# A change to a kernel

A Trainium2 kernel in Tile for eight cores. Each change is traced through the code before it is run; then its result is given, and at the end why.

## The inputs

From the reference program:

~~~python
D_MODEL = 1024
BATCH = 1
SEQ = 512
DEPTH = 2
CHUNK = 64
RMS_EPS = 1e-6
S5_WIDTH = 512
S5_GROUP_CH = 16
S5_GROUPS = S5_WIDTH // S5_GROUP_CH
S5_STATE = 64
ML_HEADS = 4
ML_HEAD_DIM = 128
ML_WIDTH = ML_HEADS * ML_HEAD_DIM
ML_CONV = 4
AB_IN = S5_WIDTH + 3 * ML_WIDTH
AB_OUT = S5_WIDTH + ML_WIDTH
SWA_Q_HEADS = 16
SWA_KV_HEADS = 2
SWA_GROUP = SWA_Q_HEADS // SWA_KV_HEADS
SWA_HEAD_DIM = 64
SWA_WINDOW = 128
SWA_WIN_CHUNKS = SWA_WINDOW // CHUNK
SWA_QKV = (SWA_Q_HEADS + 2 * SWA_KV_HEADS) * SWA_HEAD_DIM
N_REL_BUCKETS = 32
REL_MAX_DIST = 128
D_FF = 2816
FFN_CONV = 3
N_EVEN = (DEPTH + 1) // 2
N_ODD = DEPTH // 2
kernel_name = 'hybrid_s5_mlstm_swa_convffn'
~~~

The reference program's inputs, by name, type and shape, before any split over the cores:

~~~text
x: bfloat16 [1, 512, 1024]
rel_bias: bfloat16 [32, 16]
norm_mix_g: bfloat16 [2, 1024]
norm_ffn_g: bfloat16 [2, 1024]
norm_final_g: bfloat16 [1024]
ffn_w_up: bfloat16 [2, 1024, 5632]
ffn_conv_w: bfloat16 [2, 3, 2816]
ffn_conv_b: bfloat16 [2, 2816]
ffn_w_down: bfloat16 [2, 2816, 1024]
ab_w_in: bfloat16 [1, 1024, 2048]
s5_log_dt: bfloat16 [1, 32]
s5_a_re: bfloat16 [1, 32, 64]
s5_a_im: bfloat16 [1, 32, 64]
s5_b_re: bfloat16 [1, 32, 64, 16]
s5_b_im: bfloat16 [1, 32, 64, 16]
s5_c_re: bfloat16 [1, 32, 16, 64]
s5_c_im: bfloat16 [1, 32, 16, 64]
s5_d: bfloat16 [1, 512]
s5_w_glu: bfloat16 [1, 512, 512]
ml_conv_w: bfloat16 [1, 4, 512]
ml_conv_b: bfloat16 [1, 512]
ml_w_q: bfloat16 [1, 4, 128, 128]
ml_w_k: bfloat16 [1, 4, 128, 128]
ml_w_gates: bfloat16 [1, 1536, 8]
ml_b_gates: bfloat16 [1, 8]
ml_norm_g: bfloat16 [1, 512]
ab_w_out: bfloat16 [1, 1024, 1024]
swa_w_qkv: bfloat16 [1, 1024, 1280]
swa_b_qkv: bfloat16 [1, 1280]
swa_sinks: bfloat16 [1, 16]
swa_w_o: bfloat16 [1, 1024, 1024]
~~~

## The kernel

This version passes the check below. Parts that the changes do not touch are left out, as marked.

~~~python
# ... lines 1 to 4 stand in the diff
BF = mybir.dt.bfloat16
HF = mybir.dt.float16
F32 = mybir.dt.float32
I32 = mybir.dt.int32
ACT = mybir.ActivationFunctionType
OP = mybir.AluOpType
AX = mybir.AxisListType
ALL = ("core_a", "core_b", "hbm")
# ... lines 13 to 39 left out
NTAU = 9
NREV = 8
NJ = 65
NN = NTAU + NREV + NJ
def _bucket(rel):
    nb, max_exact = 16, 8
    n = np.abs(rel)
    scaled = np.log(np.maximum(n, 1) / max_exact) / np.log(128 / max_exact) * (nb - max_exact)
# ... lines 48 to 76 stand in the diff
    with (
# ... lines 78 to 81 left out
    ):
        def psum():
            return PS.tile([128, 512], F32, name="ps", tag="ps")
        def psumb(dt=BF):
            return PS.tile([128, 1024], dt, name="psb", tag="ps")
# ... lines 87 to 90 left out
        def prep(shape):
            return WK.tile(shape, F32, name="prep", tag="prep", bufs=4)
# ... lines 93 to 158 stand in the diff
        SP.dma_start(out=WKk[:], in_=ins["ml_w_k"][0, 0])
        wg8 = W.tile([128, 3, 8], BF, name="wg8")
        wg = ins["ml_w_gates"]
# ... lines 162 to 203 stand in the diff
        qib = [[W.tile([128, 8, 256], HF, name=f"QI{i}{h}") for h in range(2)] for i in range(2)]
        XN = [xnb[i % 2] for i in range(NX)]
# ... lines 206 to 208 left out
        GR = [W.tile([16, 256], F32, name=f"GR{h}") for h in range(2)]
        G2 = [W.tile([64, 256], HF, name=f"G2{h}") for h in range(2)]
# ... lines 211 to 228 stand in the diff
        V.memset(onesD[:], 1.0 / 1024)
# ... lines 230 to 233 left out
        hT = [W.tile([128, 8, 32], F32, name=f"hT{h}") for h in range(2)]
        pt = psumb()
        for d in range(8):
            T.transpose(pt[:, d * 64:(d + 1) * 64], xo[:, d * 128:(d + 1) * 128], idb[0:64, 0:64])
# ... lines 238 to 247 stand in the diff
        n_sems = 2 * (2 * NX + 3)
        with tc.collective(replica_groups=GROUPS, shared_outs=shared, sems=n_sems) as cc:
            free = list(cc.sems)
            def exchange(dst, src, dsta, **kw):
                s = free.pop(0)
                inc = cc.remote_dma_broadcast_einops(dst, src, remote_sem=s, **kw)
                cc.wait_inc(s, inc, acquire=[dsta])
            def rsqrt(y, src, eps, n):
# ... lines 256 to 259 left out
                for _ in range(2):
                    V.tensor_tensor(u[:], y, y, op=OP.mult)
                    V.tensor_tensor(u[:], u[:], xh[:], op=OP.mult)
                    V.scalar_tensor_tensor(y, u[:], 1.5, y, op0=OP.subtract, op1=OP.mult)
            def norm_scale(h, gcol, dst):
# ... lines 265 to 271 stand in the diff
                rs = WK.tile([128, 1, 32], F32, name="rs")
                rsqrt(rs[:, 0, :], p[:, 0:32], 1e-6, 32)
                V.tensor_tensor(dst, hg, rs[:].broadcast_to([128, 8, 32]), op=OP.mult)
# ... lines 275 to 286 left out
            def send_partials(i, h, lhs, rhs, nk):
                po = PO[i][h]
                for d2 in range(4):
                    p = psum()
                    for e in range(2):
                        d = 2 * d2 + e
                        for k in range(nk):
                            mm(p[:, e * 256:(e + 1) * 256], lhs(k, d), rhs(k), k == 0, k == nk - 1)
                    src = p[:].rearrange("p (d s t) -> p d s t", d=2, s=8)
                    dst = po[:, :, 2 * d2:2 * d2 + 2, :].rearrange("p s d t -> p d s t")
                    if d2 % 2 == 0:
                        A.copy(dst, src)
                    else:
                        V.tensor_copy(dst, src)
                exchange(QI[i][h][:], po[:].rearrange("p s d t -> p s (d t)"), QI[i][h][:], rearrange="R p S f -> S p R f")
# ... lines 302 to 305 left out
            are = W.tile([128, 4], F32, name="are")
            V.tensor_scalar(are[:], p[:, 0:4], -1e-4, None, op0=OP.min)
            aim = W.tile([128, 4], F32, name="aim")
            V.tensor_copy(aim[:], p[:, 4:8])
            dtt = W.tile([128, 4], F32, name="dtt")
            A.activation(dtt[:], ldt[:], ACT.Exp)
# ... lines 312 to 341 stand in the diff
            t2 = W.tile([128, 4], F32, name="t2")
            rden = W.tile([128, 4], F32, name="rden")
# ... lines 344 to 349 stand in the diff
            V.tensor_tensor(t1[:], nr[:], are[:], op=OP.mult)
            V.tensor_tensor(t2[:], ms[:, :, 1], aim[:], op=OP.mult)
            V.tensor_tensor(t1[:], t1[:], t2[:], op=OP.add)
            V.tensor_tensor(qr[:], t1[:], rden[:], op=OP.mult)
            V.tensor_tensor(t1[:], ms[:, :, 1], are[:], op=OP.mult)
# ... lines 355 to 360 stand in the diff
                return t[:].unsqueeze(2).broadcast_to([128, 4, 16])
            Bc = W.tile([128, 4, 16], F32, name="Bc")
            Bs = W.tile([128, 4, 16], F32, name="Bs")
# ... lines 364 to 366 left out
            V.tensor_tensor(Bc[:], Bc[:], tb[:], op=OP.add)
            V.tensor_tensor(Bs[:], sbB[:], bc16(qr), op=OP.mult)
# ... lines 369 to 379 stand in the diff
                return t[:].unsqueeze(2).broadcast_to([128, 4, n, 16])
# ... lines 381 to 387 stand in the diff
            SM = W.tile([128, 4, 4, 128], BF, name="SM")
# ... lines 389 to 399 stand in the diff
            Cc = W.tile([128, 4, 16], F32, name="Cc")
            Cs = W.tile([128, 4, 16], F32, name="Cs")
# ... lines 402 to 404 left out
            V.tensor_scalar(Cs[:].rearrange("p g c -> p (g c)"), p[:, 64:128], -1.0, None, op0=OP.mult)
            RR = W.tile([128, 4, 9, 16], BF, name="RR")
            RM = W.tile([128, 4, 9, 16], BF, name="RM")
# ... lines 408 to 420 stand in the diff
                mm(pk[:, :, g, :], Bpad[:, g, 64:192], RR[:, g, 1:8:2, :], True, False)
                mm(pk[:, :, g, :], Bpad[:, g, 0:128], RR[:, g, 0:8:2, :], False, True)
# ... lines 423 to 445 stand in the diff
            QT = W.tile([128, 512], HF, name="QT")
            VN = W.tile([128, 4, 128], HF, name="VN")
            OG = W.tile([128, 512], HF, name="OG")
            YY = W.tile([128, 512], HF, name="YY")
            Fb = W.tile([128, 512], F32, name="Fb")
            Mb = W.tile([128, 512], F32, name="Mb")
# ... lines 452 to 457 left out
            def s1(h):
                hs = 256 * h
                pu = psum()
                for d in range(8):
                    mm(pu[:, 0:256].rearrange("p (r t) -> p r t", r=8), WIN[:, d, 0:128], xk(0, h, d), d == 0, d == 7)
                pus = pu[0:64, 0:256].rearrange("p (j s) -> p s j", s=8)
# ... lines 464 to 470 stand in the diff
                A.copy(XMB[:, 3 + hs:3 + hs + 256], px[:, 0:256])
                pv = psum()
# ... lines 473 to 475 left out
                A.copy(vT[:], pv[:, 0:256])
                pc = psum()
# ... lines 478 to 486 stand in the diff
                mm(pq[:, 0:256], WQ[:], xc[:], True, True)
                mm(pq[:, 256:512], WKk[:], xc[:], True, True)
                A.activation(QT[:, hs:hs + 256], pq[:, 0:256], ACT.Copy, scale=0.5)
# ... lines 490 to 500 left out
            def s2(h):
                j0 = 32 * h
                ps = psum()
                for w_, base in ((SL, 0), (SM, 128)):
                    for g in range(4):
                        for i in range(4):
# ... lines 507 to 513 stand in the diff
                for g in range(4):
# ... lines 515 to 521 stand in the diff
                for g in range(4):
                    o = pi[0:32, g * 128:(g + 1) * 128].rearrange("p (t c) -> p t c", t=8)
                    mm(o, zc[:, g, :], RR[:, g, 1:9, :], True, False)
# ... lines 525 to 528 left out
                for n, tau in enumerate((1, 3, 5, 7)):
                    mm(py[0:64, (tau - 1) * 32:256], KP[:, n, :], U2[h][:, 0:(9 - tau) * 32], n == 0, False)
                for t in range(8):
# ... lines 532 to 541 stand in the diff
                hs = 256 * h
                pg = psum()
                mm(pg[:, 256:512], selF, GR[h][:], True, True)
# ... lines 545 to 551 left out
                V.scalar_tensor_tensor(ls[:], f, 0.0, ab[:], op0=OP.min, op1=OP.subtract)
                V.tensor_tensor_scan(Fb[:, hs:hs + 256], onef[:], ls[:], 0.0 if h == 0 else Fb[:, 255:256], op0=OP.mult, op1=OP.add)
                a = tmpf()
# ... lines 555 to 561 stand in the diff
                V.tensor_copy(acol[:, 2 * h:2 * h + 2], pa[:, 0:2])
                pe = psum()
# ... lines 564 to 569 left out
                for t in range(nt):
                    c0 = 128 if t == 2 * h + 1 else 0
                    diag = t >= 2 * h
                    pS = psum()
                    mm(pS[:, c0:256], KT[:, t * 128:(t + 1) * 128], QT[:, hs + c0:hs + 256], True, True)
                    D = tmpf()
                    V.tensor_scalar(D[:, c0:256], Mb[:, hs + c0:hs + 256], acol[:, t:t + 1], 0.0, op0=OP.subtract, op1=OP.max)
# ... lines 577 to 583 stand in the diff
                    for e in range(c0 // 128, 2):
                        mm(pd[:, e:e + 1], Wm[:, e * 128:(e + 1) * 128], ones[:, 0:1], t == 0 and e == 0, t == nt - 1)
                sq = tmpb(BF)
# ... lines 587 to 595 left out
                cf = WK.tile([128, 2], F32, name="cf")
                rsqrt(cf[:], dd[:], 0.0, 2)
# ... lines 598 to 604 stand in the diff
            def s4(h):
                hs = 256 * h
                pz = psum()
# ... lines 608 to 622 stand in the diff
            s4(1)
            _tap(tc, "YY", YY[:])
# ... lines 625 to 637 stand in the diff
                G.memset(GB[0][m][:, 0:2], 0.0)
            def ffn(l, h):
                hs = 256 * h
                xi = 1 + 2 * l
                vs, acts = [], []
# ... lines 643 to 648 left out
                for m in range(3):
# ... lines 650 to 655 left out
                    vs.append(v)
                for m in range(3):
                    n = 128 if m < 2 else 96
# ... lines 659 to 669 stand in the diff
                kn = (128, 128, 96)
                send_partials(xi, h, lambda k, d: WDN[l][0:kn[k], k, d * 128:(d + 1) * 128], lambda k: acts[k][0:kn[k], :], 3)
# ... lines 672 to 679 left out
            HK = W.tile([128, 128], BF, name="HK")
            for e in range(2):
                src = fd[e:e + 1, 0:128]
# ... lines 683 to 689 stand in the diff
            G.tensor_copy(B0[:], B1[:, 0, :])
            G.memset(B0[:, 0:64], -1e30)
            snf = W.tile([128, 1], F32, name="snf")
            G.tensor_copy(snf[:], snk[:])
            AK = W.tile([128, 576], HF, name="AK")
            G.memset(AK[:, 0:64], 0.0)
            AQ = W.tile([128, 512], HF, name="AQ")
            AV = W.tile([128, 8, 64], HF, name="AV")
            AVT = W.tile([64, 576], HF, name="AVT")
            G.memset(AVT[:, 0:64], 0.0)
            def attn(h):
                hs = 256 * h
# ... lines 702 to 716 stand in the diff
                V.tensor_copy(AV[:, 4 * h:4 * h + 4, :], pw[:, 0:256].rearrange("p (c v) -> p c v", c=4))
                pS = psum()
# ... lines 719 to 754 left out
            def final(h):
                xf = WK.tile([128, 8, 32], BF, name="xf")
                norm_scale(h, 32, xf[:])
# ... lines 758 to 764 stand in the diff
                    eng = SP if q % 2 == 0 else A
                    eng.dma_start(out=out[0, 256 * h:256 * h + 256, 256 * q:256 * q + 256].rearrange("(r t) f -> t r f", r=8),
                                  in_=FR[h][32 * q:32 * q + 32, :, :])
# ... lines 768 to 773 stand in the diff
# ... lines 774 to 788 left out
~~~

## The check

Each version is built for the chip and then run in the instruction-level simulator with its race detector on. The run must end, and the outputs must be finite and agree with the reference within bounds. A version can fail by a data race, a semaphore race, a deadlock, NaN or inf, wrong values, a read of memory that it has not written, or a refusal by the build. The simulator fills memory that was never written with NaN and refuses most reads of bytes that still belong to an earlier tile. Tile gives a tile its slot at its first write; tiles of one tag take their slots in the order in which the code first writes them, while other ready work may be reordered; a deadlock over slots is found when the kernel is built. The race detector takes semaphore waits and drains, with what follows from them, as order. Queue order serves between TensorE's matmuls and transposes, except in the row-tile case below; on another engine it does not order a compute instruction's write after an earlier compute instruction's read, whatever the distance. It also counts as data races, when nothing orders them, two engines on one PSUM bank and 32-partition quadrant, reads included; two matmuls from different row tiles of one tiling mode into one bank and quadrant; and two Pool instructions in which different Q7 cores both read or both write the same 16 partitions, the cores being counted from each operand's start partition. A wait on an engine's compute instruction covers its earlier compute instructions. Most reads of SBUF or PSUM bytes last written under another tensor's name are refused, padding included.

## Change 1, to the kernel above

~~~diff
--- before.py
+++ after.py
@@ -1,4 +1,5 @@
 import math
+import ml_dtypes
 import numpy as np
 import concourse.bass as bass
 from concourse import mybir
@@ -48,29 +49,35 @@
     large = np.minimum(max_exact + scaled.astype(np.int32), nb - 1)
     return (rel > 0).astype(np.int32) * nb + np.where(n < max_exact, n, large)
 def _constants():
-    c = np.zeros((128, 5 * 128 + NN + 2), np.float32)
     p = np.arange(128)
+    c = np.zeros((128, 384), np.float32)
     c[:, 0:128] = np.eye(128)
     c[:, 128:256] = (p[None, :] >= p[:, None])
-    c[:16, 256:384] = ((p[:16] % 4) == 0)[:, None]
-    c[:16, 384:512] = ((p[:16] % 4) == 1)[:, None]
-    c[:, 512:640] = ((p[:, None] // 64 == p[None, :] // 64) & (p[:, None] % 64 == 63 - p[None, :] % 64))
+    c[:, 256:384] = ((p[:, None] // 64 == p[None, :] // 64) & (p[:, None] % 64 == 63 - p[None, :] % 64))
     n = np.concatenate([np.arange(9), np.arange(7, -1, -1), 8 * np.arange(65)])
-    c[:, 640:640 + NN] = n[None]
-    c[:64, 640 + NN] = -1.0
-    c[64:, 640 + NN] = 1.0
-    c[:64, 641 + NN] = 0.25
-    c[64:, 641 + NN] = 0.5
+    f = np.zeros((128, NN + 2), np.float32)
+    f[:, 0:NN] = n[None]
+    f[:64, NN] = -1.0
+    f[64:, NN] = 1.0
+    f[:, NN + 1] = 1e-6
+    sel = np.zeros((16, 272), np.float32)
+    for s in range(8):
+        for a in range(2):
+            sel[a * 4 + s // 2, 256 + 2 * s + a] = 0.25
+    sel[:, 0:128] = ((p[:16] % 4) == 0)[:, None]
+    sel[:, 128:256] = ((p[:16] % 4) == 1)[:, None]
     hot = np.zeros((32, 192), np.float32)
     rel = np.arange(191) - 127
     hot[_bucket(rel), np.arange(191)] = 1.0
-    return c, hot
+    return c.astype(ml_dtypes.bfloat16), f, sel, hot
 def kernel(tc, ins, outs):
     nc = tc.nc
     out = outs[0]
     V, A, T, G, SP = nc.vector, nc.scalar, nc.tensor, nc.gpsimd, nc.sync
-    cn, hn = _constants()
+    cn, fn, sn, hn = _constants()
     c_dram = nc.inline_tensor(cn, name="kconst")
+    f_dram = nc.inline_tensor(fn, name="kfloat")
+    s_dram = nc.inline_tensor(sn, name="ksel")
     h_dram = nc.inline_tensor(hn, name="khot")
     pid = SP.partition_id()
     pid = SP.snap(pid, min_val=0, max_val=7)
@@ -93,66 +100,48 @@
         def mm(o, l, r, start, stop):
             T.matmul(o, l, r, start=start, stop=stop)
         xo = W.tile([64, 1024], BF, name="xo")
-        xv = ins["x"]
-        for h in range(2):
-            SP.dma_start(out=xo[32 * h:32 * h + 32, :], in_=xv[0, bass.ds(pid * 32 + 256 * h, 32), :])
-        cst = W.tile([128, 642 + NN], F32, name="cst")
+        xv = ins["x"][0].rearrange("(h t) d -> h t d", h=2)
+        SP.dma_start(out=xo[:], in_=xv[:, bass.ds(pid * 32, 32), :])
+        cst = W.tile([128, 384], BF, name="cst")
         A.dma_start(out=cst[:], in_=c_dram[:, :])
-        rows = W.tile([80, 128], BF, name="rows")
-        V.memset(rows[:], 0.0)
+        rows = W.tile([40, 128], BF, name="rows")
         A.dma_start(out=rows[0:16, :], in_=ins["norm_mix_g"][:, :].rearrange("l (d p) -> (l d) p", p=128))
         A.dma_start(out=rows[16:32, :], in_=ins["norm_ffn_g"][:, :].rearrange("l (d p) -> (l d) p", p=128))
         A.dma_start(out=rows[32:40, :], in_=ins["norm_final_g"][:].rearrange("(d p) -> d p", p=128))
-        WIN = W.tile([128, 8, 384], BF, name="WIN")
-        wi = ins["ab_w_in"][0].rearrange("(d p) c -> p d c", p=128)
-        hd = pid // 2
-        hf = pid % 2
-        SP.dma_start(out=WIN[:, :, 0:64], in_=wi[:, :, bass.ds(pid * 64, 64)])
-        SP.dma_start(out=WIN[:, :, 128:256], in_=wi[:, :, bass.ds(hd * 128 + 512, 128)])
-        SP.dma_start(out=WIN[:, :, 64:128], in_=wi[:, :, bass.ds(pid * 64 + 1536, 64)])
-        SP.dma_start(out=WIN[:, :, 320:384], in_=wi[:, :, bass.ds(pid * 64 + 1024, 64)])
-        SP.dma_start(out=WIN[:, :, 256:320], in_=wi[:, :, bass.ds(hd * 128 - hf * 64 + 1088, 64)])
+        cf32 = W.tile([128, NN + 2], F32, name="cf32")
+        A.dma_start(out=cf32[:], in_=f_dram[:, :])
+        def rep2(ap):
+            return bass.AP(ap.tensor, ap.offset, [[64, 4], [0, 2], [1, 64]])
         r2 = W.tile([8, 128], BF, name="r2")
-        for e in range(2):
-            A.dma_start(out=r2[0:4, 64 * e:64 * e + 64], in_=ins["s5_a_re"][0])
-            A.dma_start(out=r2[4:8, 64 * e:64 * e + 64], in_=ins["s5_a_im"][0])
+        A.dma_start(out=r2[0:4, :].rearrange("g (e s) -> g e s", e=2), in_=rep2(ins["s5_a_re"][0]))
+        A.dma_start(out=r2[4:8, :].rearrange("g (e s) -> g e s", e=2), in_=rep2(ins["s5_a_im"][0]))
         ldt = W.tile([128, 4], BF, name="ldt")
         A.dma_start(out=ldt[:], in_=ins["s5_log_dt"][0:1, :].broadcast_to([128, 4]))
         bA = W.tile([128, 4, 16], BF, name="bA")
         bB = W.tile([128, 4, 16], BF, name="bB")
         bre = ins["s5_b_re"][0].rearrange("g p c -> p g c")
         bim = ins["s5_b_im"][0].rearrange("g p c -> p g c")
-        SP.dma_start(out=bA[0:64], in_=bre)
-        SP.dma_start(out=bA[64:128], in_=bim)
-        SP.dma_start(out=bB[0:64], in_=bim)
-        SP.dma_start(out=bB[64:128], in_=bre)
+        A.dma_start(out=bA[0:64], in_=bre)
+        A.dma_start(out=bA[64:128], in_=bim)
+        WIN = W.tile([128, 8, 384], BF, name="WIN")
+        wi = ins["ab_w_in"][0].rearrange("(d p) c -> p d c", p=128)
+        hd = pid // 2
+        hf = pid % 2
+        SP.dma_start(out=WIN[:, :, 128:256], in_=wi[:, :, bass.ds(hd * 128 + 512, 128)])
+        rows2 = W.tile([7, 128], BF, name="rows2")
+        V.memset(rows2[:], 0.0)
+        SP.dma_start(out=rows2[0:4, :], in_=ins["ml_conv_w"][0])
+        SP.dma_start(out=rows2[4:5, :], in_=ins["ml_conv_b"][:, :])
+        SP.dma_start(out=rows2[5:6, 64:128], in_=ins["ml_norm_g"][:, :])
+        SP.dma_start(out=rows2[6:7, 64:128], in_=ins["s5_d"][:, :])
+        SP.dma_start(out=WIN[:, :, 0:64], in_=wi[:, :, bass.ds(pid * 64, 64)])
+        SP.dma_start(out=WIN[:, :, 64:128], in_=wi[:, :, bass.ds(pid * 64 + 1536, 64)])
+        SP.dma_start(out=WIN[:, :, 320:384], in_=wi[:, :, bass.ds(pid * 64 + 1024, 64)])
+        SP.dma_start(out=WIN[:, :, 256:320], in_=wi[:, :, bass.ds(hd * 128 - hf * 64 + 1088, 64)])
         cA = W.tile([64, 128], BF, name="cA")
         cB = W.tile([64, 128], BF, name="cB")
-        cre = ins["s5_c_re"][0].rearrange("g c p -> (g c) p")
-        cim = ins["s5_c_im"][0].rearrange("g c p -> (g c) p")
-        SP.dma_start(out=cA[:, 0:64], in_=cre)
-        SP.dma_start(out=cA[:, 64:128], in_=cim)
-        SP.dma_start(out=cB[:, 0:64], in_=cim)
-        SP.dma_start(out=cB[:, 64:128], in_=cre)
-        SP.dma_start(out=rows[64:68, :], in_=ins["ml_conv_w"][0])
-        SP.dma_start(out=rows[68:69, :], in_=ins["ml_conv_b"][:, :])
-        SP.dma_start(out=rows[69:70, 64:128], in_=ins["ml_norm_g"][:, :])
-        SP.dma_start(out=rows[72:73, 64:128], in_=ins["s5_d"][:, :])
-        fcw = ins["ffn_conv_w"]
-        fcb = ins["ffn_conv_b"]
-        for l in range(2):
-            for m in range(3):
-                n = 128 if m < 2 else 96
-                SP.dma_start(out=rows[40 + l * 9 + m * 3:43 + l * 9 + m * 3, 0:n], in_=fcw[l, :, m * 128:m * 128 + n])
-        for m in range(3):
-            n = 128 if m < 2 else 96
-            SP.dma_start(out=rows[58 + 2 * m:60 + 2 * m, 0:n], in_=fcb[:, m * 128:m * 128 + n])
-        bq = ins["swa_b_qkv"]
-        SP.dma_start(out=rows[70:71, :], in_=bq[:, bass.ds(pid * 128, 128)])
-        kvh = pid // 4
-        for e in range(2):
-            SP.dma_start(out=rows[71:72, 64 * e:64 * e + 64], in_=bq[:, bass.ds(kvh * 64 + 1024, 64)])
-        SP.dma_start(out=rows[73:74, 0:64], in_=bq[:, bass.ds(kvh * 64 + 1152, 64)])
+        SP.dma_start(out=cA[:, 0:64], in_=ins["s5_c_re"][0].rearrange("g c p -> (g c) p"))
+        SP.dma_start(out=cA[:, 64:128], in_=ins["s5_c_im"][0].rearrange("g c p -> (g c) p"))
         WQ = W.tile([128, 128], BF, name="WQ")
         WKk = W.tile([128, 128], BF, name="WKk")
         SP.dma_start(out=WQ[:], in_=ins["ml_w_q"][0, 0])
@@ -162,42 +151,55 @@
         SP.dma_start(out=wg8[:, 0:2, :], in_=wg[0, 0:256, :].rearrange("(t p) g -> p t g", p=128))
         SP.dma_start(out=wg8[64:128, 2, :], in_=wg[0, bass.ds(hf * 64 + 256, 64), :])
         SP.dma_start(out=wg8[0:64, 2, :], in_=wg[0, bass.ds(320 - hf * 64, 64), :])
-        bg = W.tile([16, 1], BF, name="bg")
-        for s in range(8):
-            SP.dma_start(out=bg[2 * s:2 * s + 2, :], in_=ins["ml_b_gates"][0].rearrange("(a h o) -> h a o", a=2, o=1)[s // 2])
+        bg = W.tile([8, 1], BF, name="bg")
+        SP.dma_start(out=bg[:, :], in_=ins["ml_b_gates"][0].unsqueeze(1))
+        sel = W.tile([16, 272], F32, name="sel")
+        SP.dma_start(out=sel[:], in_=s_dram[:, :])
         WGLU = W.tile([64, 8, 64], BF, name="WGLU")
         SP.dma_start(out=WGLU[:], in_=ins["s5_w_glu"][0].rearrange("(r p) c -> p r c", p=64))
         WOUT = W.tile([128, 1024], BF, name="WOUT")
+        wo2 = ins["ab_w_out"][0].rearrange("(a r) d -> a r d", a=2)
         SP.dma_start(out=WOUT[0:64, :], in_=ins["ab_w_out"][0, bass.ds(pid * 64, 64), :])
         SP.dma_start(out=WOUT[64:128, :], in_=ins["ab_w_out"][0, bass.ds(pid * 64 + 512, 64), :])
-        WUP, WDN = [], []
-        for l in range(2):
-            wu = W.tile([128, 8, 704], BF, name=f"wu{l}")
+        fcr = W.tile([11, 352], BF, name="fcr")
+        V.memset(fcr[:, 0:128], 0.0)
+        WUP = [W.tile([128, 8, 704], BF, name=f"wu{l}") for l in range(2)]
+        WDN = [W.tile([128, 3, 1024], BF, name=f"wd{l}") for l in range(2)]
+        WQKV = W.tile([128, 8, 320], BF, name="WQKV")
+        WO = W.tile([128, 1024], BF, name="WO")
+        hot = W.tile([32, 192], F32, name="hot")
+        rb = W.tile([32, 2], BF, name="rb")
+        snk = W.tile([128, 1], BF, name="snk")
+        kvh = pid // 4
+        def load_up(l):
             src = ins["ffn_w_up"][l].rearrange("(d p) c -> p d c", p=128)
             for d0 in range(0, 8, 4):
-                SP.dma_start(out=wu[:, d0:d0 + 4, 0:352], in_=src[:, d0:d0 + 4, bass.ds(pid * 352, 352)])
-                SP.dma_start(out=wu[:, d0:d0 + 4, 352:704], in_=src[:, d0:d0 + 4, bass.ds(pid * 352 + 2816, 352)])
-            wd = W.tile([128, 3, 1024], BF, name=f"wd{l}")
-            SP.dma_start(out=wd[:, 0:2, :], in_=ins["ffn_w_down"][l, 0:256, :].rearrange("(m p) d -> p m d", p=128))
-            SP.dma_start(out=wd[0:96, 2, :], in_=ins["ffn_w_down"][l, 256:352, :])
-            WUP.append(wu)
-            WDN.append(wd)
-            if l == 0:
-                WQKV = W.tile([128, 8, 320], BF, name="WQKV")
-                src = ins["swa_w_qkv"][0].rearrange("(d p) c -> p d c", p=128)
-                SP.dma_start(out=WQKV[:, :, 0:128], in_=src[:, :, bass.ds(pid * 128, 128)])
-                SP.dma_start(out=WQKV[:, :, 128:192], in_=src[:, :, bass.ds(kvh * 64 + 1024, 64)])
-                SP.dma_start(out=WQKV[:, :, 192:256], in_=src[:, :, bass.ds(kvh * 64 + 1024, 64)])
-                SP.dma_start(out=WQKV[:, :, 256:320], in_=src[:, :, bass.ds(kvh * 64 + 1152, 64)])
-                WO = W.tile([128, 1024], BF, name="WO")
-                SP.dma_start(out=WO[:], in_=ins["swa_w_o"][0])
-                hot = W.tile([32, 192], F32, name="hot")
-                SP.dma_start(out=hot[:], in_=h_dram[:, :])
-                rb = W.tile([32, 2], BF, name="rb")
-                SP.dma_start(out=rb[:], in_=ins["rel_bias"][:, :])
-                snk = W.tile([128, 1], BF, name="snk")
-                for e in range(2):
-                    SP.dma_start(out=snk[64 * e:64 * e + 64, :], in_=ins["swa_sinks"][0:1, e:e + 1].broadcast_to([64, 1]))
+                SP.dma_start(out=WUP[l][:, d0:d0 + 4, 0:352], in_=src[:, d0:d0 + 4, bass.ds(pid * 352, 352)])
+                SP.dma_start(out=WUP[l][:, d0:d0 + 4, 352:704], in_=src[:, d0:d0 + 4, bass.ds(pid * 352 + 2816, 352)])
+        def load_dn(l):
+            SP.dma_start(out=WDN[l][:, 0:2, :], in_=ins["ffn_w_down"][l, 0:256, :].rearrange("(m p) d -> p m d", p=128))
+            SP.dma_start(out=WDN[l][0:96, 2, :], in_=ins["ffn_w_down"][l, 256:352, :])
+        def load_rows3():
+            SP.dma_start(out=fcr[0:6, :], in_=ins["ffn_conv_w"].rearrange("l j c -> (l j) c"))
+            SP.dma_start(out=fcr[6:8, :], in_=ins["ffn_conv_b"][:, :])
+            bq = ins["swa_b_qkv"]
+            SP.dma_start(out=fcr[8:9, 0:128], in_=bq[:, bass.ds(pid * 128, 128)])
+            for e in range(2):
+                SP.dma_start(out=fcr[9:10, 64 * e:64 * e + 64], in_=bq[:, bass.ds(kvh * 64 + 1024, 64)])
+            SP.dma_start(out=fcr[10:11, 0:64], in_=bq[:, bass.ds(kvh * 64 + 1152, 64)])
+        def load_attn():
+            src = ins["swa_w_qkv"][0].rearrange("(d p) c -> p d c", p=128)
+            SP.dma_start(out=WQKV[:, :, 0:128], in_=src[:, :, bass.ds(pid * 128, 128)])
+            SP.dma_start(out=WQKV[:, :, 128:192], in_=src[:, :, bass.ds(kvh * 64 + 1024, 64)])
+            SP.dma_start(out=WQKV[:, :, 192:256], in_=src[:, :, bass.ds(kvh * 64 + 1024, 64)])
+            SP.dma_start(out=WQKV[:, :, 256:320], in_=src[:, :, bass.ds(kvh * 64 + 1152, 64)])
+            SP.dma_start(out=WO[:], in_=ins["swa_w_o"][0])
+            SP.dma_start(out=hot[:], in_=h_dram[:, :])
+            SP.dma_start(out=rb[:], in_=ins["rel_bias"][:, :])
+            for e in range(2):
+                SP.dma_start(out=snk[64 * e:64 * e + 64, :], in_=ins["swa_sinks"][0:1, e:e + 1].broadcast_to([64, 1]))
+        def gate(dst, dep):
+            V.tensor_copy(dst, dep)
         NX = 4
         xnb = [[W.tile([128, 8, 8, 32], HF, name=f"XN{i}{h}") for h in range(2)] for i in range(2)]
         pob = [[W.tile([128, 8, 8, 32], HF, name=f"PO{i}{h}") for h in range(2)] for i in range(1)]
@@ -211,18 +213,17 @@
         GA = [qib[1][h][0:64] for h in range(2)]
         FS = [W.tile([128, 256], BF, name=f"FS{h}") for h in range(2)]
         FR = [xnb[0][h][:].rearrange("p r d t -> p r (d t)").bitcast(BF) for h in range(2)]
-        idb = W.tile([128, 128], BF, name="idb")
-        V.tensor_copy(idb[:], cst[:, 0:128])
+        idb = cst[:, 0:128]
         idh = W.tile([128, 128], HF, name="idh")
-        V.tensor_copy(idh[:], cst[:, 0:128])
-        trib = W.tile([128, 128], HF, name="trib")
-        G.tensor_copy(trib[:], cst[:, 128:256])
-        flipb = W.tile([128, 128], BF, name="flipb")
-        G.tensor_copy(flipb[:], cst[:, 512:640])
-        sgn = cst[:, 640 + NN:641 + NN]
-        scl = cst[:, 641 + NN:642 + NN]
-        selI = cst[0:16, 256:384]
-        selF = cst[0:16, 384:512]
+        V.tensor_copy(idh[:], idb)
+        trib = cst[:, 128:256]
+        flipb = cst[:, 256:384]
+        eyef = W.tile([128, 128], F32, name="eyef")
+        G.tensor_copy(eyef[:], idb)
+        sgn = cf32[:, NN:NN + 1]
+        eps = cf32[:, NN + 1:NN + 2]
+        selI = sel[:, 0:128]
+        selF = sel[:, 128:256]
         ones = W.tile([128, 128], BF, name="ones")
         V.memset(ones[:], 1.0)
         onesD = W.tile([128, 128], BF, name="onesD")
@@ -238,10 +239,10 @@
         ptv = pt[:, 0:512].rearrange("p (d k) -> p d k", d=8)
         for h in range(2):
             V.tensor_copy(hT[h][:], ptv[:, :, 32 * h:32 * h + 32])
-        PRM = W.tile([128, 80], F32, name="PRM")
+        PRG = W.tile([128, 40], F32, name="PRG")
         pr = psumb()
-        T.transpose(pr[:, 0:80], rows[:, :], idb[0:80, 0:80])
-        V.tensor_copy(PRM[:], pr[:, 0:80])
+        T.transpose(pr[:, 0:40], rows[:, :], idb[0:40, 0:40])
+        V.tensor_copy(PRG[:], pr[:, 0:40])
         GROUPS = [list(range(8))]
         shared = [t[:] for i in range(2) for h in range(2) for t in (xnb[i][h], qib[i][h])]
         shared += [t[:] for t in GR]
@@ -265,7 +266,7 @@
                 sq = WK.tile([128, 8, 32], BF, name="sq")
                 A.activation(sq[:], hT[h][:], ACT.Square)
                 hg = tmpf()[:].rearrange("p (d t) -> p d t", d=8)
-                G.tensor_tensor(hg, hT[h][:], PRM[:, gcol:gcol + 8].unsqueeze(2).broadcast_to([128, 8, 32]), op=OP.mult)
+                V.tensor_tensor(hg, hT[h][:], PRG[:, gcol:gcol + 8].unsqueeze(2).broadcast_to([128, 8, 32]), op=OP.mult)
                 p = psum()
                 for d in range(8):
                     mm(p[:, 0:32], onesD[:], sq[:, d, :], d == 0, d == 7)
@@ -312,30 +313,30 @@
             rd = W.tile([128, 4, 1], F32, name="rd")
             V.tensor_tensor(rd[:, :, 0], are[:], dtt[:], op=OP.mult)
             th = W.tile([128, 4, 1], F32, name="th")
-            V.tensor_tensor(th[:, :, 0], aim[:], dtt[:], op=OP.mult)
-            nl = cst[:, 640:640 + NN]
-            ang = prep([128, 2, 4, NN])
-            V.tensor_tensor(ang[:, 0], th[:].broadcast_to([128, 4, NN]), nl.unsqueeze(1).broadcast_to([128, 4, NN]), op=OP.mult)
-            V.tensor_scalar(ang[:, 1], ang[:, 0], math.pi / 2, None, op0=OP.add)
-            kk = prep([128, 2, 4, NN])
+            V.scalar_tensor_tensor(th[:, :, 0], aim[:], 1.0 / (2 * math.pi), dtt[:], op0=OP.mult, op1=OP.mult)
+            nl = cf32[:, 0:NN]
+            NP = NTAU + NREV
             MAGIC = 12582912.0
-            V.tensor_scalar(kk[:], ang[:], 1.0 / (2 * math.pi), None, op0=OP.mult)
-            V.tensor_scalar(kk[:], kk[:], MAGIC, None, op0=OP.add)
-            V.tensor_scalar(kk[:], kk[:], MAGIC, None, op0=OP.subtract)
-            V.scalar_tensor_tensor(ang[:].rearrange("p a g n -> p (a g n)"), kk[:].rearrange("p a g n -> p (a g n)"),
-                                   -2 * math.pi, ang[:].rearrange("p a g n -> p (a g n)"), op0=OP.mult, op1=OP.add)
-            V.tensor_scalar(ang[:], ang[:], 3.1415925, -3.1415925, op0=OP.min, op1=OP.max)
-            sc = W.tile([128, 2, 4, NN], F32, name="sc")
-            A.activation(sc[:], ang[:], ACT.Sin)
-            sinT, cosT = sc[:, 0], sc[:, 1]
-            NP = NTAU + NREV
+            def sincos(lo, n, name):
+                tn = prep([128, 2, 4, n])
+                V.tensor_tensor(tn[:, 0], th[:].broadcast_to([128, 4, n]), nl[:, lo:lo + n].unsqueeze(1).broadcast_to([128, 4, n]), op=OP.mult)
+                V.tensor_scalar(tn[:, 1], tn[:, 0], 0.25, None, op0=OP.add)
+                kk = prep([128, 2, 4, n])
+                V.tensor_scalar(kk[:], tn[:], MAGIC, None, op0=OP.add)
+                f = "p a g n -> p (a g n)"
+                V.scalar_tensor_tensor(tn[:].rearrange(f), kk[:].rearrange(f), MAGIC, tn[:].rearrange(f), op0=OP.subtract, op1=OP.subtract)
+                o = W.tile([128, 2, 4, n], F32, name=name)
+                A.activation(o[:], tn[:], ACT.Sin, scale=-2 * 3.1415925)
+                return o[:, 0], o[:, 1]
             mag = W.tile([128, 4, NP], F32, name="mag")
             V.tensor_tensor(mag[:], rd[:].broadcast_to([128, 4, NP]), nl[:, 0:NP].unsqueeze(1).broadcast_to([128, 4, NP]), op=OP.mult)
             A.activation(mag[:], mag[:], ACT.Exp)
+            sinP, cosP = sincos(0, NP, "scP")
             mc = W.tile([128, 4, NP], F32, name="mc")
-            V.tensor_tensor(mc[:], mag[:], cosT[:, :, 0:NP], op=OP.mult)
+            V.tensor_tensor(mc[:], mag[:], cosP, op=OP.mult)
             ms = W.tile([128, 4, NP], F32, name="ms")
-            V.tensor_tensor(ms[:], mag[:], sinT[:, :, 0:NP], op=OP.mult)
+            V.tensor_tensor(ms[:], mag[:], sinP, op=OP.mult)
+            sinT, cosT = sincos(NP, NJ, "scT")
             nr = W.tile([128, 4], F32, name="nr")
             V.tensor_scalar(nr[:], mc[:, :, 1], -1.0, None, op0=OP.add)
             t1 = W.tile([128, 4], F32, name="t1")
@@ -344,6 +345,7 @@
             V.tensor_tensor(t1[:], are[:], are[:], op=OP.mult)
             V.tensor_tensor(t2[:], aim[:], aim[:], op=OP.mult)
             V.tensor_tensor(t1[:], t1[:], t2[:], op=OP.add)
+            V.tensor_scalar(t1[:], t1[:], 4.0, None, op0=OP.mult)
             V.reciprocal(rden[:], t1[:])
             qr = W.tile([128, 4], F32, name="qr")
             qi = W.tile([128, 4], F32, name="qi")
@@ -355,6 +357,8 @@
             V.tensor_tensor(t2[:], nr[:], aim[:], op=OP.mult)
             V.tensor_tensor(t1[:], t1[:], t2[:], op=OP.subtract)
             V.tensor_tensor(qi[:], t1[:], rden[:], op=OP.mult)
+            V.tensor_copy(bB[0:64], bA[64:128])
+            V.tensor_copy(bB[64:128], bA[0:64])
             sbB = W.tile([128, 4, 16], F32, name="sbB")
             V.tensor_scalar(sbB[:], bB[:], sgn, None, op0=OP.mult)
             def bc16(t):
@@ -369,11 +373,11 @@
             V.tensor_tensor(tb[:], bA[:], bc16(qi), op=OP.mult)
             V.tensor_tensor(Bs[:], Bs[:], tb[:], op=OP.subtract)
             Bpad = W.tile([128, 4, 192], BF, name="Bpad")
-            G.memset(Bpad[:], 0.0)
+            V.memset(Bpad[:], 0.0)
             for g in range(4):
                 V.tensor_copy(Bpad[:, g, 64 + 16 * g:80 + 16 * g], Bc[:, g, :])
             Wt = W.tile([128, 4, 8, 64], BF, name="Wt")
-            G.memset(Wt[:], 0.0)
+            V.memset(Wt[:], 0.0)
             wa = prep([128, 4, 8, 16])
             wb = prep([128, 4, 8, 16])
             def b4(t, n):
@@ -381,7 +385,7 @@
             def m4(t, lo, n):
                 return t[:, :, lo:lo + n].unsqueeze(3).broadcast_to([128, 4, n, 16])
             V.tensor_tensor(wa[:], b4(Bc, 8), m4(mc, NTAU, 8), op=OP.mult)
-            G.tensor_tensor(wb[:], b4(Bs, 8), m4(ms, NTAU, 8), op=OP.mult)
+            V.tensor_tensor(wb[:], b4(Bs, 8), m4(ms, NTAU, 8), op=OP.mult)
             for g in range(4):
                 V.tensor_tensor(Wt[:, g, :, 16 * g:16 * g + 16], wa[:, g], wb[:, g], op=OP.add)
             SL = W.tile([128, 4, 4, 128], BF, name="SL")
@@ -389,11 +393,13 @@
             for g in range(4):
                 p = psumb()
                 for i in range(4):
-                    T.transpose(p[:, i * 128:(i + 1) * 128], Wt[:, g, 2 * i:2 * i + 2, :].rearrange("p s c -> p (s c)"), idb[:])
+                    T.transpose(p[:, i * 128:(i + 1) * 128], Wt[:, g, 2 * i:2 * i + 2, :].rearrange("p s c -> p (s c)"), idb)
                 pv = p[:, 0:512].rearrange("p (i s) -> p i s", i=4)
                 A.copy(SL[:, g], pv)
                 V.tensor_copy(SM[:, g, :, 0:64], pv[:, :, 64:128])
                 V.tensor_scalar(SM[:, g, :, 64:128], pv[:, :, 0:64], -1.0, None, op0=OP.mult)
+            V.tensor_copy(cB[:, 0:64], cA[:, 64:128])
+            V.tensor_copy(cB[:, 64:128], cA[:, 0:64])
             p = psumb()
             T.transpose(p[:, 0:64], cA[:, :], idb[0:64, 0:64])
             T.transpose(p[:, 64:128], cB[:, :], idb[0:64, 0:64])
@@ -408,13 +414,21 @@
             ra = prep([128, 4, 9, 16])
             rb_ = prep([128, 4, 9, 16])
             V.tensor_tensor(ra[:], b4(Cc, 9), m4(mc, 0, 9), op=OP.mult)
-            G.tensor_tensor(rb_[:], b4(Cs, 9), m4(ms, 0, 9), op=OP.mult)
+            V.tensor_tensor(rb_[:], b4(Cs, 9), m4(ms, 0, 9), op=OP.mult)
             V.tensor_tensor(RR[:], ra[:], rb_[:], op=OP.add)
             ra2 = prep([128, 4, 9, 16])
             rb2 = prep([128, 4, 9, 16])
             G.tensor_tensor(ra2[:], b4(Cs, 9), m4(mc, 0, 9), op=OP.mult)
             G.tensor_tensor(rb2[:], b4(Cc, 9), m4(ms, 0, 9), op=OP.mult)
             G.tensor_tensor(RM[:], ra2[:], rb2[:], op=OP.subtract)
+            PR2 = W.tile([128, 7], F32, name="PR2")
+            p = psumb()
+            T.transpose(p[:, 0:7], rows2[:, :], idb[0:7, 0:7])
+            V.tensor_copy(PR2[:], p[:, 0:7])
+            hp2 = W.tile([128, 7], F32, name="hp2")
+            V.tensor_scalar(hp2[:], PR2[:], 0.5, None, op0=OP.mult)
+            p25 = W.tile([128, 1], F32, name="p25")
+            V.tensor_scalar(p25[:], PR2[:, 6:7], 0.25, None, op0=OP.mult)
             p = psum()
             pk = p[:, 0:256].rearrange("p (t g c) -> p t g c", t=4, g=4)
             for g in range(4):
@@ -423,23 +437,23 @@
             KP = W.tile([128, 4, 64], BF, name="KP")
             V.tensor_copy(KP[0:64], p[0:64, 0:256].rearrange("p (t c) -> p t c", t=4))
             V.tensor_copy(KP[64:128, 1:4, :], p[64:128, 64:256].rearrange("p (t c) -> p t c", t=3))
-            V.scalar_tensor_tensor(KP[64:128, 0, :], cst[64:128, 64:128], PRM[64:128, 72:73], p[64:128, 0:64], op0=OP.mult, op1=OP.add)
+            V.scalar_tensor_tensor(KP[64:128, 0, :], idb[64:128, 64:128], p25[64:128], p[64:128, 0:64], op0=OP.mult, op1=OP.add)
             r8 = W.tile([128, 4, 32], F32, name="r8")
-            G.tensor_copy(r8[:], mag[:, :, 8:9].broadcast_to([128, 4, 32]))
+            V.tensor_copy(r8[:], mag[:, :, 8:9].broadcast_to([128, 4, 32]))
             Z = W.tile([128, 4, 65], F32, name="Z")
             V.memset(Z[:, :, 0:1], 0.0)
-            PRH = W.tile([128, 80], F32, name="PRH")
-            G.tensor_scalar(PRH[:], PRM[:], 0.5, None, op0=OP.mult)
             DML = W.tile([128, 4, 128], HF, name="DML")
             for j in range(4):
-                G.tensor_scalar(DML[:, j, :], idh[:], PRM[:, 64 + j:65 + j], None, op0=OP.mult)
+                V.tensor_scalar(DML[:, j, :], idh[:], PR2[:, j:j + 1], None, op0=OP.mult)
             wg16 = W.tile([128, 3, 8, 2], BF, name="wg16")
             for e in range(2):
                 G.tensor_copy(wg16[:, :, e::2, :], wg8[:].rearrange("p t (a s) -> p t s a", a=2))
+            bgf = W.tile([8, 1], F32, name="bgf")
+            V.tensor_copy(bgf[:], bg[:])
+            p = psum()
+            mm(p[0:16, 0:1], sel[0:8, 256:272], bgf[:], True, True)
             bg4 = W.tile([16, 1], F32, name="bg4")
-            G.tensor_scalar(bg4[:], bg[:], 0.25, None, op0=OP.mult)
-            WOs = WOUT
-            G.tensor_scalar(WOs[:], WOUT[:], scl, None, op0=OP.mult)
+            V.tensor_copy(bg4[:], p[0:16, 0:1])
             XMB = W.tile([128, 515], HF, name="XMB")
             G.memset(XMB[:, 0:3], 0.0)
             KT = W.tile([128, 512], HF, name="KT")
@@ -464,7 +478,7 @@
                 V.tensor_copy(U2[h][0:64, 32:288].rearrange("p (s j) -> p s j", s=8), pus)
                 V.tensor_copy(U2[h][64:128, 0:256].rearrange("p (s j) -> p s j", s=8), pus)
                 A.activation(OG[64:128, hs:hs + 256], pu[64:128, 0:256], ACT.Tanh, scale=0.5)
-                G.tensor_scalar(OG[64:128, hs:hs + 256], OG[64:128, hs:hs + 256], 1.0, PRM[64:128, 69:70], op0=OP.add, op1=OP.mult)
+                V.tensor_scalar(OG[64:128, hs:hs + 256], OG[64:128, hs:hs + 256], 1.0, hp2[64:128, 5:6], op0=OP.add, op1=OP.mult)
                 px = psum()
                 for d in range(8):
                     mm(px[:, 0:256].rearrange("p (r t) -> p r t", r=8), WIN[:, d, 128:256], xk(0, h, d), d == 0, d == 7)
@@ -478,9 +492,9 @@
                 for j in range(4):
                     mm(pc[:, 0:256], DML[:, j, :], XMB[:, hs + j:hs + j + 256], j == 0, j == 3)
                 tz = tmpf()
-                A.activation(tz[:], pc[:, 0:256], ACT.Tanh, bias=PRH[:, 68:69], scale=0.5)
+                A.activation(tz[:], pc[:, 0:256], ACT.Tanh, bias=hp2[:, 4:5], scale=0.5)
                 zz = tmpf()
-                V.tensor_scalar(zz[:], pc[:, 0:256], PRM[:, 68:69], None, op0=OP.add)
+                V.tensor_scalar(zz[:], pc[:, 0:256], PR2[:, 4:5], None, op0=OP.add)
                 xc = tmpb()
                 V.scalar_tensor_tensor(xc[:], tz[:], 1.0, zz[:], op0=OP.add, op1=OP.mult)
                 pq = psum()
@@ -507,7 +521,7 @@
                             mm(ps[:, base + g * 32:base + g * 32 + 32], w_[:, g, i, :], U2[h][:, (2 * i + 1) * 32:(2 * i + 2) * 32], i == 0, i == 3)
                 m1 = tmpf()[:, 0:128].rearrange("p (g j) -> p g j", g=4)
                 m2 = tmpf()[:, 0:128].rearrange("p (g j) -> p g j", g=4)
-                tab = slice(NP + j0 + 1, NP + j0 + 33)
+                tab = slice(j0 + 1, j0 + 33)
                 V.tensor_tensor(m1, ps[:, 0:128].rearrange("p (g j) -> p g j", g=4), cosT[:, :, tab], op=OP.mult)
                 V.tensor_tensor(m2, ps[:, 128:256].rearrange("p (g j) -> p g j", g=4), sinT[:, :, tab], op=OP.mult)
                 V.tensor_tensor(m1, m1, m2, op=OP.add)
@@ -515,7 +529,7 @@
                     V.tensor_tensor_scan(Z[:, g, j0 + 1:j0 + 33], r8[:, g, :], m1[:, g, :], Z[:, g, j0:j0 + 1], op0=OP.mult, op1=OP.add)
                 zc = WK.tile([128, 4, 32], BF, name="zc")
                 zs = WK.tile([128, 4, 32], BF, name="zs")
-                tab = slice(NP + j0, NP + j0 + 32)
+                tab = slice(j0, j0 + 32)
                 V.tensor_tensor(zc[:], Z[:, :, j0:j0 + 32], cosT[:, :, tab], op=OP.mult)
                 V.tensor_tensor(zs[:], Z[:, :, j0:j0 + 32], sinT[:, :, tab], op=OP.mult)
                 pi = psum()
@@ -532,10 +546,10 @@
                     mm(py[0:64, t * 32:(t + 1) * 32], YI[:, t].rearrange("p g c -> p (g c)"), idb[0:32, 0:32], False, t == 7)
                 y = py[0:64, 0:256]
                 sq = tmpf()[0:64, :]
-                A.activation(sq, y, ACT.Square)
+                A.activation(sq, y, ACT.Square, scale=4.0)
                 V.tensor_scalar(sq, sq, 0.044715, 1.0, op0=OP.mult, op1=OP.add)
                 V.tensor_tensor(sq, sq, y, op=OP.mult)
-                A.activation(sq, sq, ACT.Tanh, scale=math.sqrt(2 / math.pi))
+                A.activation(sq, sq, ACT.Tanh, scale=4 * math.sqrt(2 / math.pi))
                 V.scalar_tensor_tensor(G2[h][:], sq, 1.0, y, op0=OP.add, op1=OP.mult)
                 exchange(GA[h], G2[h][:], GA[h], repeat="R p f -> S p R f")
             def s3(h):
@@ -555,7 +569,7 @@
                 V.tensor_tensor(a[:], pg[:, 0:256], Fb[:, hs:hs + 256], op=OP.subtract)
                 V.tensor_tensor_scan(Mb[:, hs:hs + 256], a[:], a[:], 0.0 if h == 0 else Mb[:, 255:256], op0=OP.max, op1=OP.max)
                 mt = tmpf()
-                G.tensor_tensor(mt[:], Fb[:, hs:hs + 256], Mb[:, hs:hs + 256], op=OP.add)
+                V.tensor_tensor(mt[:], Fb[:, hs:hs + 256], Mb[:, hs:hs + 256], op=OP.add)
                 pa = psum()
                 for e in range(2):
                     mm(pa[:, e:e + 1], a[0:1, e * 128:(e + 1) * 128], onef[0:1, 0:1], True, True)
@@ -577,7 +591,7 @@
                     Db = tmpb()
                     A.activation(Db[:, c0:256], D[:, c0:256], ACT.Exp, scale=-1.0)
                     if diag:
-                        V.tensor_tensor(Db[:, c0:c0 + 128], Db[:, c0:c0 + 128], trib[:], op=OP.mult)
+                        V.tensor_tensor(Db[:, c0:c0 + 128], Db[:, c0:c0 + 128], trib, op=OP.mult)
                     Wm = tmpb()
                     V.scalar_tensor_tensor(Wm[:, c0:256], pS[:, c0:256], 128 ** -0.5, Db[:, c0:256], op0=OP.mult, op1=OP.mult)
                     mm(pn[:, c0:256], VN[:, t, :], Wm[:, c0:256], t == 0, t == nt - 1)
@@ -598,7 +612,7 @@
                 hi = slice(64, 128)
                 pc = psum()
                 for e in range(2):
-                    mm(pc[hi, e * 128:(e + 1) * 128], cf[:, e:e + 1].broadcast_to([128, 64]), cst[:, 0:128], True, True)
+                    mm(pc[hi, e * 128:(e + 1) * 128], cf[:, e:e + 1].broadcast_to([128, 64]), eyef[:], True, True)
                 og = tmpf()
                 V.tensor_tensor(og[hi], pc[hi, 0:256], OG[hi, hs:hs + 256], op=OP.mult)
                 V.tensor_tensor(YY[hi, hs:hs + 256], pn[hi, 0:256], og[hi], op=OP.mult)
@@ -608,15 +622,22 @@
                 for r in range(8):
                     mm(pz[0:64, 0:256], WGLU[:, r, :], GA[h][:, r, :], r == 0, r == 7)
                 tg = WK.tile([64, 256], HF, name="tg")
-                A.activation(tg[:], pz[0:64, 0:256], ACT.Tanh, scale=0.25)
+                A.activation(tg[:], pz[0:64, 0:256], ACT.Tanh)
                 V.scalar_tensor_tensor(YY[0:64, hs:hs + 256].rearrange("p (j s) -> p s j", s=8),
                                        tg[:].rearrange("p (s j) -> p s j", s=8), 1.0,
                                        G2[h][:].rearrange("p (s j) -> p s j", s=8), op0=OP.add, op1=OP.mult)
-                send_partials(0, h, lambda k, d: WOs[:, d * 128:(d + 1) * 128], lambda k: YY[:, hs:hs + 256], 1)
+                send_partials(0, h, lambda k, d: WOUT[:, d * 128:(d + 1) * 128], lambda k: YY[:, hs:hs + 256], 1)
             s1(0)
+            gate(WUP[0][0:1, 0, 0:1], XN[0][1][0:1, 0, 0, 0:1])
+            gate(WUP[0][0:1, 0, 352:353], XN[0][1][0:1, 0, 0, 0:1])
+            load_rows3()
+            load_up(0)
+            load_dn(0)
             s2(0)
             s1(1)
             s2(1)
+            gate(WQKV[0:1, 0, 0:1], GR[1][0:1, 0:1])
+            load_attn()
             s3(0)
             s4(0)
             s3(1)
@@ -625,13 +646,23 @@
             _tap(tc, "U2", U2[0][:])
             _tap(tc, "QT", QT[:])
             _tap(tc, "XMB", XMB[:])
+            PRF = W.tile([128, 3, 11], F32, name="PRF")
+            NBF = W.tile([128, 3, 8], F32, name="NBF")
+            p = psumb()
+            for m in range(3):
+                n = 128 if m < 2 else 96
+                T.transpose(p[0:n, m * 16:m * 16 + 11], fcr[:, m * 128:m * 128 + n], idb[0:11, 0:11])
+            for m in range(3):
+                n = 128 if m < 2 else 96
+                V.tensor_copy(PRF[0:n, m], p[0:n, m * 16:m * 16 + 11])
+                V.tensor_scalar(NBF[0:n, m], p[0:n, m * 16:m * 16 + 8], 0.5, None, op0=OP.mult)
             DF = []
             for l in range(2):
                 df = W.tile([128, 3, 3, 128], HF, name=f"DF{l}")
                 for m in range(3):
+                    n = 128 if m < 2 else 96
                     for j in range(3):
-                        c = 40 + l * 9 + m * 3 + j
-                        G.tensor_scalar(df[:, m, j, :], idh[:], PRM[:, c:c + 1], None, op0=OP.mult)
+                        V.tensor_scalar(df[0:n, m, j, 0:n], idh[0:n, 0:n], PRF[0:n, m, l * 3 + j:l * 3 + j + 1], None, op0=OP.mult)
                 DF.append(df)
             GB = [[W.tile([128, 514], HF, name=f"GB{m}") for m in range(3)]] * 2
             for m in range(3):
@@ -659,11 +690,10 @@
                     p = psum()
                     for j in range(3):
                         mm(p[0:n, 0:256], DF[l][0:n, m, j, 0:n], GB[l][m][0:n, hs + j:hs + j + 256], j == 0, j == 2)
-                    c = 58 + 2 * m + l
                     t = tmpb()
-                    A.activation(t[0:n], p[0:n, 0:256], ACT.Tanh, bias=PRH[0:n, c:c + 1], scale=0.5)
+                    A.activation(t[0:n], p[0:n, 0:256], ACT.Tanh, bias=NBF[0:n, m, 6 + l:7 + l], scale=0.5)
                     u = tmpb()
-                    V.scalar_tensor_tensor(u[0:n], p[0:n, 0:256], PRM[0:n, c:c + 1], vs[m][0:n], op0=OP.add, op1=OP.mult)
+                    V.scalar_tensor_tensor(u[0:n], p[0:n, 0:256], PRF[0:n, m, 6 + l:7 + l], vs[m][0:n], op0=OP.add, op1=OP.mult)
                     a = WK.tile([128, 256], HF, name=f"fa{m}")
                     V.scalar_tensor_tensor(a[0:n], t[0:n], 1.0, u[0:n], op0=OP.add, op1=OP.mult)
                     acts.append(a)
@@ -683,7 +713,7 @@
                 hank = bass.AP(src.tensor, src.offset, [[1, 64], [1, 128]])
                 SP.dma_start(out=HK[64 * e:64 * e + 64, :], in_=hank)
             p = psum()
-            mm(p[:, 0:128], flipb[:], HK[:], True, True)
+            mm(p[:, 0:128], flipb, HK[:], True, True)
             B1 = W.tile([128, 1, 128], F32, name="B1")
             A.copy(B1[:, 0, :], p[:, 0:128])
             B0 = W.tile([128, 128], F32, name="B0")
@@ -702,15 +732,15 @@
                 pq = psum()
                 for d in range(8):
                     mm(pq[:, 0:256].rearrange("p (r t) -> p r t", r=8), WQKV[:, d, 0:128], xk(2, h, d), d == 0, d == 7)
-                A.activation(AQ[:, hs:hs + 256], pq[:, 0:256], ACT.Identity, bias=PRM[:, 70:71])
+                A.activation(AQ[:, hs:hs + 256], pq[:, 0:256], ACT.Identity, bias=PRF[:, 0, 8:9])
                 pk_ = psum()
                 for d in range(8):
                     mm(pk_[:, 0:256].rearrange("p (r t) -> p r t", r=8), WQKV[:, d, 128:256], xk(2, h, d), d == 0, d == 7)
-                A.activation(AK[:, 64 + hs:320 + hs], pk_[:, 0:256], ACT.Identity, bias=PRM[:, 71:72])
+                A.activation(AK[:, 64 + hs:320 + hs], pk_[:, 0:256], ACT.Identity, bias=PRF[:, 0, 9:10])
                 pv = psum()
                 for d in range(8):
                     mm(pv[0:64, 0:256].rearrange("p (r t) -> p r t", r=8), WQKV[:, d, 256:320], xk(2, h, d), d == 0, d == 7)
-                A.activation(AVT[:, 64 + hs:320 + hs], pv[0:64, 0:256], ACT.Identity, bias=PRM[0:64, 73:74])
+                A.activation(AVT[:, 64 + hs:320 + hs], pv[0:64, 0:256], ACT.Identity, bias=PRF[0:64, 0, 10:11])
                 pw = psumb(HF)
                 for c in range(4):
                     T.transpose(pw[:, c * 64:(c + 1) * 64], AVT[:, hs + 64 * c:hs + 64 * c + 128], idh[0:64, 0:64])
@@ -758,7 +788,7 @@
                 p = psumb()
                 for d in range(8):
                     q, e = d // 2, d % 2
-                    T.transpose(p[32 * q:32 * q + 32, e * 128:(e + 1) * 128], xf[:, d, :], idb[:])
+                    T.transpose(p[32 * q:32 * q + 32, e * 128:(e + 1) * 128], xf[:, d, :], idb)
                 A.copy(FS[h][:], p[:, 0:256])
                 exchange(FR[h], FS[h][:], FR[h], repeat="R p f -> S p R f")
                 for q in range(4):
@@ -768,6 +798,10 @@
             for h in range(2):
                 add_partials(0, h)
                 norm_send(1, h, 16)
+            gate(WUP[1][0:1, 0, 0:1], XN[1][1][0:1, 0, 0, 0:1])
+            gate(WUP[1][0:1, 0, 352:353], XN[1][1][0:1, 0, 0, 0:1])
+            load_up(1)
+            load_dn(1)
             _tap(tc, "h1", hT[0][:])
             for h in range(2):
                 ffn(0, h)
~~~

### Trace

1. Hunks in order.
 - Constants split into a bf16 `cst` [128,384], `cf32`, `sel` and `hot`.
 - `xo` loads in one DMA. `rows` shrinks to 40 partitions. `r2` loads through a repeating AP. `bB` and `cB` lose their DMAs. `rows2` [7,128] is new.
 - `bg` becomes 8 rows. `fcr` [11,352] is new, and late weights load through functions and `gate`.
 - `idb`, `trib` and `flipb` become views of `cst`; `eyef` is new; `PRM` becomes `PRG`.
 - The angle tables become two `sincos` calls on the `prep` tag. `t1` gains a factor of 4 before the reciprocal.
 - Many Pool operations move to Vector. `PR2`, `hp2`, `p25` and `bgf` are new.
 - The scales in s1, s2 and s4 change. `load_*` and `gate` calls are inserted.
 - `PRF` and `NBF` come from transposes of `fcr`, and `DF` narrows to n. Biases move to `PRF`.

2. Selection constants. For s=0, a=0, row 0, column 256 holds 0.25. For s=3, a=1, row 5, column 263. For s=7, a=1, row 7, column 271. `sel[0:8, 256:272]` against `bgf` [8,1] gives 16 rows, row 2s+a holding a quarter of gate bias (a, s//2). That is the old `bg4`. Both operands are F32, K=8, and `bgf` is written just above by `V.tensor_copy(bgf[:], bg[:])`. Closed.

3. Loads. `rep2` walks [[64,4],[0,2],[1,64]] over a 4x64 source into a destination viewed [4,2,64]; only the source repeats, which the DMA page of the Trainium skill allows. `xo` is [64,1024] while its source is [2,32,1024]: 65536 elements on both sides in the same order. Whether the builder demands equal shapes is not visible; element order 32h+t agrees with the old loop.

4. `rows` and `rows2`. Rows 0:16, 16:32 and 32:40 fill all 40 partitions, so dropping the memset leaves no hole. `rows2` is zeroed by `V.memset(rows2[:], 0.0)` before rows 5 and 6 are half filled. The transpose `p[:, 0:7]` has an odd count, and the PSUM page warns that an odd count zeroes the half-word after the last element. That is column 7, which nobody reads. Closed.

5. `sincos`. Is the argument right? `tn` holds turns; `kk` is tn + MAGIC, rounded when stored as F32. `(kk - MAGIC) - tn` is minus the fraction, within ±0.5, and the activation scale -2·3.1415925 yields sin within ±π. Adding 0.25 turns yields cosine. First call: lo=0, n=17; second: lo=17, n=65. `tab` becomes j0+1..j0+33, at most 65 for h=1. The indices fit. Four `prep` tiles rotate, each with its last read before a fifth is needed: `wa` takes a slot whose `tn` or older tile is consumed earlier in the code. No slot cycle appears.

6. Scaling. t1·4 before the reciprocal makes B, hence y, a quarter; `p25` gives the D term the same quarter. `Square` with scale 4 restores y², and the tanh scale has 4. G2 is then gelu/2 where it was 2·gelu. The old gate argument was 0.25·2·gW = 0.5·gW; the new one is gW/2 with scale 1. YY is (1+tanh)·gelu/2, equal to the old product after its 0.25. On the upper half, `hp2` carries the old 0.5. Removing `WOs` is consistent.

7. Copies between halves. `V.tensor_copy(bB[0:64], bA[64:128])` has a single input, so the two-quadrant hang clause does not apply. `bA` is written by two DMAs on the scalar queue, and Tile draws the dependency. `cB` is the same. The KP line takes `idb[64:128]`, `p25[64:128]` and PSUM from 64:128; only one tensor input is in PSUM.

8. Gates. `gate(WUP[0][0:1, 0, 0:1], XN[0][1]...)` writes one element that the later DMA overwrites; Tile orders that write after the copy. Only the d0=0 blocks are gated, but the others write ungated bytes that nobody reads yet. Could the new read of `XN[0][1]` meet a remote write? That buffer is next refilled at exchange index 2, and partials sent between are built by later Vector copies, whose completion covers the earlier gate. `GR[1]` is filled in s1(1), before its gate; `XN[1][1]` before the last gate. Closed.

9. `fcr`. Who writes each byte before it is read? `V.memset(fcr[:, 0:128], 0.0)` covers columns 0:128 of all 11 rows. `load_rows3` writes `fcr[0:6, :]` and `fcr[6:8, :]` over all 352 columns. Row 8 gets `0:128`, row 9 two blocks of 64, row 10 `0:64`. So rows 8, 9 and 10 have no writer for columns 128:352. The readers are:
 `T.transpose(p[0:n, m * 16:m * 16 + 11], fcr[:, m * 128:m * 128 + n], idb[0:11, 0:11])`.
 - m=0: columns 0:128, all 11 rows written.
 - m=1: columns 128:256 of all 11 rows; rows 8:11 were never written.
 - m=2: columns 256:352; the same three rows were never written.

 This read is unconditional and independent of schedule. The old `rows` was zeroed in full, which covered such padding; the new memset stops at 128.

10. What follows from it. PSUM columns 24:27 and 40:43 take the unwritten values. `V.tensor_copy(PRF[0:n, m], p[0:n, m * 16:m * 16 + 11])` carries them on. Later uses of `PRF` columns 8:11 take m=0 only, and `NBF` takes columns 0:8, so under pure data movement the bad values reach no output. If the transpose is evaluated as a product with the identity, NaN times 0 spoils the whole row sum, taps included. The TensorE page of the Trainium skill describes it as a matmul `in.T @ identity`. Either way the read itself is of memory that nothing has written, and the check lists such a read among the ways to fail.

11. Remaining places. `PRF[0:n, m]` at m=2 leaves rows 96:128 unwritten, but `DF`, the biases and the u line all slice 0:n. `df[0:n, m, j, 0:n]` matches `DF[l][0:n, m, j, 0:n]`. The `attn` biases use m=0, where n is 128. `eps` and `wo2` are unused in the printed lines. `eyef` is written by Pool from SBUF and read as F32 by the matmul with F32 `cf`. `trib` is now bf16 with half-precision `Db`, legal on Vector.

12. Weighing. The arithmetic rework, gates and tables hold together. The one certain fault is the transposes of `fcr` for m=1 and m=2, reading rows 8:11 at columns 128:352, which nothing writes. The forecast is a read of never-written memory, which may instead be reported as NaN on the way. A pass remains possible only if the check ignores values that no output uses.

Verdict before the run: it reads memory that it has not written, or goes out of bounds (chance of passing: 30 in 100).

### Result

The version produced NaN or inf.

~~~text
concourse.bass_interp.WorkerFailure: Worker process crashed during simulation: 2 (exit code 1), 3 (exit code 1), 4 (exit code 1), 6 (exit code 1), 7 (exit code 1)
Worker 2 raised bass_rust.NonfiniteError: psb_1008 has 384 nan elements, 27.27272727272727%
(The other workers' errors are in this exception's `raised`, and on stderr.)
~~~

## Trying a fix

Step 9 found it. Worker 2's 384 NaN at 27.27% mean 1408 elements: the m=1 transpose, 128 by 11, with `fcr` rows 8:11 giving 128 each. Zeroing all 352 columns before `load_rows3` cures m=1 and m=2 together; no DMA needs changing.

~~~diff
--- before.py
+++ after.py
@@ -163,5 +163,5 @@
         SP.dma_start(out=WOUT[64:128, :], in_=ins["ab_w_out"][0, bass.ds(pid * 64 + 512, 64), :])
         fcr = W.tile([11, 352], BF, name="fcr")
-        V.memset(fcr[:, 0:128], 0.0)
+        V.memset(fcr[:], 0.0)
         WUP = [W.tile([128, 8, 704], BF, name=f"wu{l}") for l in range(2)]
         WDN = [W.tile([128, 3, 1024], BF, name=f"wd{l}") for l in range(2)]
~~~

Every byte of the 11 rows now has a writer, and the row DMAs already follow the memset on columns 0:128, so they follow it on the rest too. No tile grows and no slot is added. `rows2` is zeroed whole already. What remains is a fault hidden behind this point: the narrowed `DF`, the gates before the later loads, or a reuse of `XN` buffers by remote writes. None is visible, so a pass is likely. Chance of passing: 80 in 100.

The patched version passed the check.

The run confirms that the wider memset removes the NaN and that no second fault stood behind it in the simulator; the patched version was not run on a chip. The patch cures the fault: rows 8:11 now hold zeros wherever `load_rows3` writes nothing. It gives up no part of the change and adds no wait, since the DMAs into `fcr` already overlapped the memset at columns 0:128. The gates and the narrowed `DF` were not tested alone.

## Why change 1 failed

The deciding rule, that never-written memory is NaN and a nonfinite value can stop the run where it is read, comes from the check and the message. In the earlier passing kernel `V.memset(rows[:], 0.0)` protected the padding.

On a chip, likely only the checker objects: `attn` reads its bias columns at m=0 and `NBF` takes columns 0:8, so leftover bytes would go to columns that nobody reads. This was not run, and it assumes that a leftover NaN pattern stays in its own column of the transpose.

The trace in hindsight. Step 9 decided it, and it holds. The run reported the fault as NaN in the transpose's PSUM output rather than as a refused read, a form that step 12 allowed for.

Step 7's "`cB` is the same" holds for the dependency but not for the queue: the two loads of `cA` are issued on `SP`, not on the scalar queue, which changes nothing here. Step 10 left open whether NaN spreads through the identity product; the count in the message settles that in the simulator it stays in three columns. Step 12's doubt, that values no output uses might be ignored, is settled: they are not.

Step 8 rested on left-out lines for where `GR[1]` and the `XN` buffers are filled. The trace named no second fault, and the patched version passed without showing one.

To carry over. When a change packs rows of different lengths into one tile and narrows the memset that filled their padding, compare the written columns of each row with the full rectangle that a later transpose reads, even where no output uses the extra columns.
